# A change to a kernel

A Trainium2 kernel in Tile for eight cores. Each change is traced through the code before it is run; then its result is given, and at the end why.

## The inputs

From the reference program:

~~~python
D_MODEL = 2048
BATCH = 1
SEQ = 256
DEPTH = 2
N_A_LAYERS = max(1, DEPTH // 2)
N_B_LAYERS = DEPTH - N_A_LAYERS
D_SGU = D_MODEL
SGU_CHUNK = 128
SGU_GROUPS = 16
SGU_GROUP_DIM = D_SGU // SGU_GROUPS
HEAD_DIM = 128
N_HEADS = D_MODEL // HEAD_DIM
MOBA_BLOCK = 256
MOBA_TOPK = 3
Q_CHUNK = 8
D_FF = -(-8 * D_MODEL // (3 * 256)) * 256
EPS = 1e-6
kernel_name = "yoco_sgu_moba_hybrid"
_drawn_inputs = setup_float32
def setup_float32(seed: int = 0) -> dict:
    key = jax.random.key(0)
    ks = iter(jax.random.split(key, 32))
    f32 = jnp.float32
    nrm = lambda shape, scale: jax.random.normal(next(ks), shape, f32) * scale
    gain = lambda shape: 1.0 + 0.02 * jax.random.normal(next(ks), shape, f32)
    return {
        "x": jax.random.normal(next(ks), (BATCH, SEQ, D_MODEL), f32),
        "a_norm": gain((N_A_LAYERS, D_MODEL)),
        "a_w_in": nrm((N_A_LAYERS, D_MODEL, 2 * D_SGU), D_MODEL ** -0.5),
        "a_ln_g": gain((N_A_LAYERS, D_SGU)),
        "a_ln_b": nrm((N_A_LAYERS, D_SGU), 0.02),
        "a_w_s": nrm((N_A_LAYERS, SGU_GROUPS, SGU_CHUNK, SGU_CHUNK), SGU_CHUNK ** -0.5),
        "a_b_s": gain((N_A_LAYERS, SGU_GROUPS, SGU_CHUNK)),
        "a_w_out": nrm((N_A_LAYERS, D_SGU, D_MODEL), D_SGU ** -0.5),
        "kv_norm": gain((D_MODEL,)),
        "w_k": nrm((D_MODEL, D_MODEL), D_MODEL ** -0.5),
        "w_v": nrm((D_MODEL, D_MODEL), D_MODEL ** -0.5),
        "k_norm": gain((HEAD_DIM,)),
        "b_norm": gain((N_B_LAYERS, D_MODEL)),
        "b_w_q": nrm((N_B_LAYERS, D_MODEL, D_MODEL), D_MODEL ** -0.5),
        "b_q_norm": gain((N_B_LAYERS, HEAD_DIM)),
        "b_w_o": nrm((N_B_LAYERS, D_MODEL, D_MODEL), D_MODEL ** -0.5),
        "ffn_norm": gain((DEPTH, D_MODEL)),
        "ffn_w_gate": nrm((DEPTH, D_MODEL, D_FF), D_MODEL ** -0.5),
        "ffn_w_up": nrm((DEPTH, D_MODEL, D_FF), D_MODEL ** -0.5),
        "ffn_w_down": nrm((DEPTH, D_FF, D_MODEL), D_FF ** -0.5),
    }
def setup_float32(seed=0):
    import zlib
    import numpy as np
    out = dict(_drawn_inputs(seed))
    spreads = {}
    factors = {'a_norm': 3.049,
     'a_ln_g': 7.11,
     'a_ln_b': 6.998,
     'a_b_s': 4.636,
     'kv_norm': 8.0,
     'k_norm': 8.0,
     'b_norm': 8.0,
     'b_q_norm': 8.0,
     'ffn_norm': 3.37}
    for name, (base, spread) in spreads.items():
        noise = np.random.default_rng([zlib.crc32(name.encode()), seed]).standard_normal(out[name].shape)
        drawn = base * np.exp(spread * noise) if base else spread * noise
        out[name] = __import__('jax').numpy.asarray(drawn.astype(out[name].dtype))
    for name, factor in factors.items():
        out[name] = (out[name] * factor).astype(out[name].dtype)
    return out
def setup_inputs():
    return {k: jnp.asarray(v).astype(jnp.bfloat16) for k, v in setup_float32(0).items()}
~~~

## The kernel

This version passes the check below.

~~~python
from concourse import mybir, bass, masks
CORES = ("core_a", "core_b", "hbm")
EPS = 1e-6
def input_shard_spec():
    return {
        "a_ln_g": (None, CORES),
        "a_ln_b": (None, CORES),
        "a_w_s": (None, CORES, None, None),
        "a_b_s": (None, CORES, None),
        "a_w_out": (None, None, CORES),
        "w_k": (None, CORES),
        "w_v": (None, CORES),
        "b_w_q": (None, None, CORES),
        "b_w_o": (None, None, CORES),
        "ffn_norm": (None, CORES),
        "ffn_w_gate": (None, None, CORES),
        "ffn_w_up": (None, None, CORES),
    }
def kernel(tc, ins, outs):
    nc = tc.nc
    BF, F32, HF = mybir.dt.bfloat16, mybir.dt.float32, mybir.dt.float16
    A = mybir.ActivationFunctionType
    O = mybir.AluOpType
    X = mybir.AxisListType.X
    ET = mybir.EngineType
    CH = (0, 1)
    RSQ = 2048 ** -0.5
    import contextlib
    with contextlib.ExitStack() as es:
        wp = es.enter_context(tc.sbuf_pool(name="wp", bufs=1))
        sp = es.enter_context(tc.sbuf_pool(name="sp", bufs=2))
        mm = es.enter_context(tc.psum_pool(name="mm", bufs=4))
        tr = es.enter_context(tc.psum_pool(name="tr", bufs=2))
        st = es.enter_context(tc.psum_pool(name="st", bufs=2))
        es.enter_context(tc.manual_schedule(engines={ET.PE, ET.Activation, ET.DVE, ET.Pool, ET.SP}))
        win_t = wp.tile([128, 8192], BF, name="win")
        win = win_t[:].rearrange("p (k c) -> p k c", c=512)
        wout = wp.tile([128, 16, 256], BF, name="wout")
        gu = wp.tile([128, 16, 1408], BF, name="gu")
        dn = wp.tile([128, 12288], BF, name="dn")
        qh = wp.tile([128, 12288], BF, name="qh")
        wo = wout
        qkv = qh[:].rearrange("p (k c) -> p k c", c=768)
        x_t = wp.tile([128, 6144], BF, name="x_t")
        xn0 = wp.tile([128, 2048], BF, name="xn0")
        aa_t = wp.tile([128, 4096], BF, name="aa_t")
        hg = [x_t[:, 0:6144].rearrange("p (r i s) -> p r i s", r=8, i=6), qh[:, 0:6144].rearrange("p (r i s) -> p r i s", r=8, i=6)]
        dn0 = dn[:].rearrange("p (i c) -> p i c", c=2048)
        dn1 = dn[:].rearrange("p (r i c) -> p r i c", r=8, i=6)
        ag1 = [wp.tile([128, 8, 2, 128], BF, name=f"ag1_{c}") for c in CH]
        ag2 = [wp.tile([128, 8, 2, 128], BF, name=f"ag2_{c}") for c in CH]
        ag3 = [wp.tile([128, 8, 2, 128], BF, name=f"ag3_{c}") for c in CH]
        aa = [aa_t[:, c * 2048:(c + 1) * 2048].rearrange("p (j r f) -> p j r f", j=2, r=8) for c in CH]
        part_ = [win_t[:, 4096 + c * 2048:4096 + (c + 1) * 2048].rearrange("p (j r f) -> p j r f", j=2, r=8) for c in CH]
        wf = win_t[:, 0:4096].bitcast(F32)
        su_, gl_ = [wf[:, q * 768:(q + 1) * 768].rearrange("p (i s) -> p i s", i=6) for q in range(2)]
        pe_ = wf[:, 1536:2048].rearrange("p (h k) -> p h k", h=2)
        ga = [t[:].rearrange("p r i f -> p r (i f)") for t in ag3]
        bnr = [wp.tile([128, 8, 6], F32, name=f"bnr{c}") for c in CH]
        srow = [[wp.tile([8, 128], F32, name=f"srow{k}_{c}") for c in CH] for k in range(3)]
        ident = wp.tile([128, 128], BF, name="ident")
        idf = wp.tile([128, 128], F32, name="idf")
        ones = wp.tile([128, 128], BF, name="ones")
        onesf = wp.tile([128, 128], F32, name="onesf")
        tri = wp.tile([128, 128], F32, name="tri")
        cmask = wp.tile([128, 128], BF, name="cmask")
        masks.make_identity(nc, ident[:])
        warm = gu[:, 15, 0:512]
        nc.vector.memset(warm, 1.0)
        for _ in range(14):
            wps = st.tile([128, 512], F32, name="wps", tag="st")
            nc.tensor.matmul(wps[:], lhsT=warm[:, 0:128], rhs=warm, start=True, stop=True)
        nc.vector.memset(onesf[:], 1.0)
        nc.vector.memset(ones[:], 1.0)
        shared = [qh, x_t, *ag1, *ag2, *ag3, aa_t, *bnr, *srow[0], *srow[1], *srow[2]]
        NS = 40
        cc = es.enter_context(tc.collective(replica_groups=[list(range(8))], shared_outs=[t[:] for t in shared], sems=NS))
        sems = list(cc.sems)
        def bcast(dst, src, tens, pat="R p i s -> S p R i s", kind="repeat"):
            sem = sems.pop(0)
            inc = cc.remote_dma_broadcast_einops(dst, src, remote_sem=sem, **{kind: pat})
            cc.wait_inc(sem, inc, acquire=[dst])
        masks.make_identity(nc, idf[:])
        mh = wp.tile([128, 4], F32, name="mh")
        nc.vector.memset(mh[:], -0.5)
        def rsqrt(o, i, n=1):
            nc.gpsimd.tensor_tensor(o, i, mh[:, 0:n], O.pow)
        def bcast_row(r):
            d = sp.tile([128, 128], F32, name="dg", tag="w5", bufs=3)
            nc.vector.tensor_scalar(d[:], idf[:], r, None, O.mult)
            rp = st.tile([128, 512], F32, name="rp", tag="st")
            nc.tensor.matmul(rp[:, 0:128], lhsT=onesf[:], rhs=d[:], start=True, stop=True)
            return rp
        masks.make_causal_mask(nc, cmask[:], -1e30)
        nc.gpsimd.memset(tri[:], 1.0)
        nc.gpsimd.affine_select(out=tri[:], in_=tri[:], compare_op=O.is_ge, fill=0.0, base=0, pattern=[[1, 128]], channel_multiplier=-1)
        x = ins["x"][0]
        nc.scalar.preload_act_table(A.Gelu_apprx_tanh)
        xn = [xn0[:], x_t[:, 0:2048]]
        for h in range(2):
            nc.sync.dma_start(out=xn[0][:, h * 1024:(h + 1) * 1024], in_=x[0:128, h * 1024:(h + 1) * 1024])
        pid = nc.sync.partition_id()
        G = wp.tile([54, 128], BF, name="G")
        rowv = lambda a: a.rearrange("(r f) -> r f", f=128)
        nc.scalar.dma_start(out=G[0:16, :], in_=rowv(ins["a_norm"][0]))
        ws = wp.tile([128, 2, 128], BF, name="ws")
        lng = wp.tile([128, 256], BF, name="lng")
        lnb = wp.tile([128, 256], BF, name="lnb")
        bsr = wp.tile([1, 256], BF, name="bsr")
        def late_loads(part):
            if part == 0:
                nc.gpsimd.dma_start(out=ws[:], in_=ins["a_w_s"][0].rearrange("g t s -> t g s"))
                nc.gpsimd.dma_start(out=G[48:52, :], in_=ins["ffn_norm"].rearrange("l (r f) -> (l r) f", f=128))
                nc.gpsimd.dma_start(out=bsr[:], in_=ins["a_b_s"][0].flatten().unsqueeze(0))
                return
            nc.gpsimd.dma_start(out=lng[:], in_=ins["a_ln_g"][0].partition_broadcast(128))
            nc.gpsimd.dma_start(out=lnb[:], in_=ins["a_ln_b"][0].partition_broadcast(128))
            nc.gpsimd.dma_start(out=G[16:32, :], in_=rowv(ins["b_norm"][0]))
            nc.gpsimd.dma_start(out=G[32:48, :], in_=rowv(ins["kv_norm"]))
            nc.gpsimd.dma_start(out=G[52:53, :], in_=rowv(ins["k_norm"]))
            nc.gpsimd.dma_start(out=G[53:54, :], in_=rowv(ins["b_q_norm"][0]))
        kview = lambda a: a.rearrange("(k p) c -> p k c", p=128)
        xown = [wp.tile([128, 256], BF, name=f"xown{c}") for c in CH]
        wlist = []
        def wd(o, i):
            d = nc.sync.dma_start(out=o, in_=i)
            if len(wlist) >= 4:
                tc.add_manual_dep(d.ins, wlist[-4].ins.name,
                                  mybir.DependencyInfo(mybir.DependencyClass.Sync, mybir.DependencyReason.DATA), reason="weight queue depth")
            wlist.append(d)
        def load_k(dst, src, step):
            for k in range(0, 16, step):
                wd(dst[:, k:k + step, :], src[:, k:k + step, :])
        wi = kview(ins["a_w_in"][0])
        for k in range(0, 16, 4):
            if k == 12:
                wd(xn[1], x[128:256, :])
            for h in range(2):
                wd(win[:, k:k + 4, h * 256:(h + 1) * 256],
                                  wi[:, k:k + 4, bass.ds(pid * 256 + h * 2048, 256)])
        for c in CH:
            wd(xown[c][:], x[c * 128:(c + 1) * 128, bass.ds(pid * 256, 256)])
        load_k(wout, kview(ins["a_w_out"][0]), 4)
        def load_gu(l):
            g, u = kview(ins["ffn_w_gate"][l]), kview(ins["ffn_w_up"][l])
            for (lo, hi), (ul, uh) in (((0, 256), (0, 320)), ((256, 704), (320, 704))):
                st_ = 4 if hi == 256 else 2
                for k in range(0, 16, st_):
                    wd(gu[:, k:k + st_, lo:hi], g[:, k:k + st_, lo:hi])
                    wd(gu[:, k:k + st_, 704 + ul:704 + uh], u[:, k:k + st_, ul:uh])
        load_gu(0)
        for i in range(6):
            n = 128 if i < 5 else 64
            for h in range(2):
                wd(dn0[0:n, i, h * 1024:(h + 1) * 1024], ins["ffn_w_down"][0][bass.ds(pid * 704 + i * 128, n), h * 1024:(h + 1) * 1024])
        for j, w in enumerate((ins["b_w_q"][0], ins["w_k"], ins["w_v"])):
            wv = kview(w)
            for k in range(0, 16, 4):
                wd(qkv[:, k:k + 4, j * 256:(j + 1) * 256], wv[:, k:k + 4, :])
        gT = wp.tile([128, 54], F32, name="gT")
        an, bn, kvn, fn, kg, qg = gT[:, 0:16], gT[:, 16:32], gT[:, 32:48], gT[:, 48:52], gT[:, 52:53], gT[:, 53:54]
        def gains(lo, hi):
            p = tr.tile([128, 1024], BF, name="gtp", tag="tr")
            nc.tensor.transpose(p[:, 0:hi], G[0:hi, :], ident[0:hi, 0:hi])
            nc.vector.tensor_copy(gT[:, lo:hi], p[:, lo:hi])
        xT, rsn, rsb, cmp_ = [None, None], [None, None], [None, None], [None, None]
        rr_ = [None, None]
        def stage0_ss(c):
            ss = sp.tile([128, 2], F32, name="ss")
            junk = ag3[c][:].rearrange("p r i s -> p (r i s)")
            nc.scalar.activation(junk[:, 0:1024], xn[c][:, 0:1024], A.Square, scale=RSQ, accum_out=ss[:, 0:1])
            nc.vector.scalar_tensor_tensor(junk[:, 1024:2048], xn[c][:, 1024:2048], 1.0 / 2048, xn[c][:, 1024:2048], O.mult, O.mult, accum_out=ss[:, 1:2])
            m = sp.tile([128, 1], F32, name="rm")
            nc.vector.scalar_tensor_tensor(m[:], ss[:, 0:1], EPS, ss[:, 1:2], O.add, O.add)
            r = sp.tile([128, 1], F32, name="rr")
            rsqrt(r[:], m[:])
            rr_[c] = r
        def stage0(c):
            r = rr_[c]
            if c == 0:
                gains(0, 16)
            db = sp.tile([128, 128], BF, name="db")
            nc.vector.tensor_scalar(db[:], ident[:], r[:], None, O.mult)
            xT[c] = x_t[:, 2048 + c * 2048:2048 + (c + 1) * 2048].bitcast(HF).rearrange("p (k s) -> p k s", k=16)
            for h in range(4):
                p = tr.tile([128, 4, 128], F32, name="xtp", tag="tr")
                for k in range(4):
                    nc.tensor.matmul(p[:, k, :], lhsT=xn[c][:, (h * 4 + k) * 128:(h * 4 + k + 1) * 128], rhs=db[:], start=True, stop=True)
                if h % 2 == 0:
                    nc.vector.tensor_tensor(xT[c][:, h * 4:h * 4 + 4, :], p[:],
                                            an[:, h * 4:h * 4 + 4].unsqueeze(2).to_broadcast([128, 4, 128]), O.mult)
                else:
                    for k in range(4):
                        nc.scalar.activation(xT[c][:, h * 4 + k, :], p[:, k, :], A.Copy, scale=an[:, h * 4 + k:h * 4 + k + 1])
            rb = sp.tile([128, 1], BF, name="rb")
            nc.vector.tensor_copy(rb[:], r[:])
            rf = sp.tile([128, 1], F32, name="rf")
            nc.vector.tensor_copy(rf[:], rb[:])
            nc.vector.reciprocal(rf[:], rf[:])
            rsn[c] = wp.tile([128, 1], F32, name=f"rsn{c}")
            nc.vector.tensor_tensor(rsn[c][:], rf[:], r[:], O.mult)
        def stage0b(c):
            rp = bcast_row(rsn[c][:])
            rsb[c] = wp.tile([128, 128], F32, name=f"rsb{c}")
            nc.vector.tensor_copy(rsb[c][:], rp[:, 0:128])
        uT, vv, xo = [None] * 2, [None] * 2, [None] * 2
        def stage1(c):
            up = mm.tile([128, 512], F32, name="up", tag="mm")
            vp = mm.tile([128, 512], F32, name="vp", tag="mm")
            for k in range(16):
                f = dict(start=k == 0, stop=k == 15)
                for m in range(2):
                    nc.tensor.matmul(up[:, m * 128:(m + 1) * 128], lhsT=win[:, k, m * 128:(m + 1) * 128], rhs=xT[c][:, k, :],
                                     start=k == 0 and m == 0, stop=k == 15 and m == 1)
                nc.tensor.matmul(vp[:, 0:256], lhsT=xT[c][:, k, :], rhs=win[:, k, 256:512], **f)
                if k == 4:
                    stage0b(c)
                if k == 10 and c == 0:
                    stage0_ss(1)
                if k % 4 == 3 and k < 15:
                    yield "pe", 1.05
            vv[c] = sp.tile([128, 256], F32, name=f"vv{c}", tag="vv")
            nc.scalar.activation(vv[c][:], vp[:, 0:256], A.Gelu_apprx_tanh, scale=rsn[c][:])
            bs = sp.tile([128, 6], F32, name="bs")
            nc.vector.bn_stats(bs[:], vv[c][:])
            bcast(bnr[c][:], bs[:], bnr[c], "R p f -> S p R f")
            ut = sp.tile([128, 256], F32, name="ut", tag="w1", bufs=2)
            nc.vector.tensor_tensor(ut[:].rearrange("p (m s) -> p m s", m=2), up[:, 0:256].rearrange("p (m s) -> p m s", m=2),
                                    rsb[c][:].unsqueeze(1).to_broadcast([128, 2, 128]), O.mult)
            uT[c] = sp.tile([128, 256], F32, name=f"uT{c}", tag="uT")
            nc.scalar.activation(uT[c][:], ut[:], A.Gelu_apprx_tanh)
            yield "pe", 1.05
            yield "lat", 3.7
            yield from stage_mix(c)
        xg = [None] * 2
        def make_xg(c, r, gain):
            xg[c] = sp.tile([128, 2, 128], F32, name=f"xg{c}", tag=f"xg{c}", bufs=1)
            for m in range(2):
                nc.vector.tensor_scalar(xg[c][:, m, :], r[:, m, :], gain[:, m:m + 1], None, O.mult)
        def own_x(c):
            p = tr.tile([128, 2, 128], BF, name="xop", tag="tr")
            for m in range(2):
                nc.tensor.transpose(p[:, m, :], xown[c][:, m * 128:(m + 1) * 128], ident[:])
            xo[c] = sp.tile([128, 2, 128], F32, name=f"xo{c}", tag=f"xr{c}")
            nc.vector.tensor_copy(xo[c][:], p[:])
            make_xg(c, xo[c], fn[:, 0:2])
        wT = wp.tile([128, 2, 128], BF, name="wT")
        def setup_ws():
            p = tr.tile([128, 2, 128], BF, name="wsp", tag="tr")
            for g in range(2):
                nc.tensor.transpose(p[:, g, :], ws[:, g, :], ident[:])
            nc.vector.tensor_tensor(wT[:], p[:], tri[:].unsqueeze(1).to_broadcast([128, 2, 128]), O.mult)
        def stage_mix(c):
            mp = mm.tile([128, 512], F32, name="mp", tag="mm")
            for g in range(2):
                nc.tensor.matmul(mp[:, g * 128:(g + 1) * 128], lhsT=ones[0:1, :], rhs=bsr[:, g * 128:(g + 1) * 128], start=g == 0, stop=False)
            ag = sp.tile([128, 2], F32, name="ag")
            nc.vector.bn_aggr(ag[:], bnr[c][:])
            rs = sp.tile([128, 1], F32, name="rs")
            nc.vector.tensor_scalar(ag[:, 1:2], ag[:, 1:2], EPS, None, O.add)
            rsqrt(rs[:], ag[:, 1:2])
            t = sp.tile([128, 256], F32, name="nt", tag="w1", bufs=2)
            nc.vector.scalar_tensor_tensor(t[:], vv[c][:], ag[:, 0:1], lng[:], O.subtract, O.mult)
            n = sp.tile([128, 256], HF, name="nn", tag="w3", bufs=3)
            nc.vector.scalar_tensor_tensor(n[:], t[:], rs[:], lnb[:], O.mult, O.add)
            yield "lat", 1.3
            for g in range(2):
                nc.tensor.matmul(mp[:, g * 128:(g + 1) * 128], lhsT=n[:, g * 128:(g + 1) * 128], rhs=wT[:, g, :], start=False, stop=g == 1)
            y = sp.tile([128, 2, 128], BF, name="y", tag="snd", bufs=4)
            nc.vector.tensor_tensor(y[:].rearrange("p g t -> p (g t)"), mp[:, 0:256], uT[c][:], O.mult)
            bcast(ag1[c][:], y[:], ag1[c])
            yield "pe", 0.2
        mb, rn = [None] * 2, [None] * 2
        def stats(c, r, srow_c, nat=False):
            yield "lat", 0.8
            sq = sp.tile([128, 2, 128], BF, name="sq", tag="w3", bufs=3)
            nc.scalar.activation(sq[:], r[:], A.Square, scale=RSQ)
            p = st.tile([128, 512], F32, name="sqp", tag="st")
            for m in range(2):
                nc.tensor.matmul(p[0:1, 0:128], lhsT=ones[:, 0:1], rhs=sq[:, m, :], start=m == 0, stop=m == 1)
            rr = sp.tile([1, 128], F32, name="srs")
            nc.vector.tensor_copy(rr[:], p[0:1, 0:128])
            bcast(srow_c[:], rr[:], srow_c, "R p f -> S (R p) f")
            yield "lat", 4.5
            p = st.tile([128, 512], F32, name="rsp", tag="st")
            nc.tensor.matmul(p[:, 0:1], lhsT=srow_c[:], rhs=onesf[0:8, 0:1], start=True, stop=True)
            m = sp.tile([128, 1], F32, name="rm")
            nc.vector.tensor_scalar(m[:], p[:, 0:1], EPS, None, O.add)
            rn[c] = sp.tile([128, 1], F32, name="rn")
            rsqrt(rn[c][:], m[:])
            if nat:
                mb[c] = sp.tile([128, 2], F32, name="mb")
                nc.vector.tensor_scalar(mb[c][:, 0:1], m[:], EPS, None, O.mult)
                nc.vector.tensor_tensor(mb[c][:, 1:2], m[:], rn[c][:], O.mult)
            yield "lat", 1.2
            rp = bcast_row(rn[c][:])
            rsb[c] = sp.tile([128, 128], F32, name="rsb_")
            nc.vector.tensor_copy(rsb[c][:], rp[:, 0:128])
            yield "pe", 0.3
            yield "set", ("rsb", c)
        xr = [None] * 2
        def stage_out(c, w, src, dst, gain, srow_c, name, res):
            pm = []
            s = sp.tile([128, 2, 128], BF, name="sx", tag="snd", bufs=4)
            for m in range(2):
                p = mm.tile([128, 512], F32, name="op", tag="mm")
                pm.append(p)
                for k in range(16):
                    nc.tensor.matmul(p[:, 0:128], lhsT=w[:, k, m * 128:(m + 1) * 128],
                                     rhs=src[:, k // 2, k % 2, :], start=k == 0, stop=k == 15)
                nc.vector.scalar_tensor_tensor(s[:, m, :], p[:, 0:128], gain[:, m:m + 1], xg[c][:, m, :], O.mult, O.add)
                if m == 0:
                    yield "pe", 1.05
            bcast(dst[:], s[:], dst)
            r = sp.tile([128, 2, 128], F32, name=f"{name}{c}", tag=f"xr{c}")
            for m in range(2):
                nc.vector.tensor_tensor(r[:, m, :], pm[m][:, 0:128], res[:, m, :], O.add)
            xr[c] = r
            yield "pe", 1.05
            yield "clear", ("rsb", c)
            yield "spawn", stats(c, r, srow_c)
        hT = [None] * 2
        def stage_gu(c, src, srow_c, l):
            h = hT[c] = sp.tile([128, 6, 128], BF, name="hT")
            su = su_
            ga_ = gl_
            def evac(i, p):
                P = 128 if i < 5 else 64
                g = sp.tile([128, 128], F32, name="sc", tag="w5", bufs=3)
                nc.vector.tensor_tensor(g[0:P, :], p[0:P, 0:128], rsb[c][0:P, :], O.mult)
                t = sp.tile([128, 128], F32, name="tt")
                nc.scalar.activation(t[0:P, :], g[0:P, :], A.Tanh, scale=0.5)
                if i < 5:
                    nc.vector.tensor_tensor(su[64:128, i, :], p[0:64, 128:256], rsb[c][0:64, :], O.mult)
                    nc.vector.tensor_tensor(su[0:64, i + 1, :], p[64:128, 128:256], rsb[c][64:128, :], O.mult)
                else:
                    nc.vector.tensor_tensor(su[0:64, 0, :], p[64:128, 0:128], rsb[c][64:128, :], O.mult)
                nc.vector.scalar_tensor_tensor(ga_[0:P, i, :], t[0:P, :], 1.0, g[0:P, :], O.add, O.mult)
                if i > 0:
                    nc.vector.scalar_tensor_tensor(h[0:P, i, :], ga_[0:P, i, :], 0.5, su[0:P, i, :], O.mult, O.mult)
                if i == 5:
                    nc.vector.scalar_tensor_tensor(h[:, 0, :], ga_[:, 0, :], 0.5, su[:, 0, :], O.mult, O.mult)
                if l == 0 and not c:
                    pass
                if l == 1 and i in (2, 4):
                    bcast(hg[c][:, :, i - 1:i + 1, :], h[:, i - 1:i + 1, :], qh)
                if l == 1 and i == 5:
                    bcast(hg[c][:, :, 0, :], h[:, 0, :], qh, "R p s -> S p R s")
                    bcast(hg[c][0:64, :, 5, :], h[0:64, 5, :], qh, "R p s -> S p R s")
            todo = []
            for i in range(6):
                if l == 0 and c == 0:
                    yield "at", (0, 23.0, 26.0, 31.0, 33.0, 35.0)[i]
                p = mm.tile([128, 512], F32, name="gp", tag="mm")
                cols = (i * 128, 768 + i * 128) if i < 5 else (640,)
                for m, lo in enumerate(cols):
                    for k in range(16):
                        nc.tensor.matmul(p[:, m * 128:(m + 1) * 128], lhsT=gu[:, k, lo:lo + 128],
                                         rhs=src[:, k // 2, k % 2, :], start=k == 0, stop=k == 15)
                todo.append((i, p))
                if ("rsb", c) in flags:
                    for a in todo:
                        evac(*a)
                    todo = []
                elif i == 1:
                    yield "pe", 2.1
                    yield "wait", ("rsb", c)
                    for a in todo:
                        evac(*a)
                    todo = []
                    continue
                yield "pe", 2.1 if i < 5 else 1.05
            assert not todo
        def stage_down0(c):
            h = hT[c]
            part = part_[c]
            for j in range(2):
                for b in range(2):
                    p = mm.tile([128, 512], F32, name="dp", tag="mm")
                    for r in range(4):
                        m = 2 * (4 * b + r) + j
                        for i in (1, 2, 3, 4, 5, 0):
                            K = 128 if i < 5 else 64
                            nc.tensor.matmul(p[:, r * 128:(r + 1) * 128], lhsT=dn0[0:K, i, m * 128:(m + 1) * 128], rhs=h[0:K, i, :],
                                             start=i == 1, stop=i == 0)
                    dst = part[:, j, 4 * b:4 * b + 4, :].rearrange("p r s -> p (r s)")
                    if b == 0:
                        nc.scalar.activation(dst, p[:], A.Copy)
                    else:
                        nc.scalar.activation(dst[:, 0:256], p[:, 0:256], A.Copy)
                        nc.vector.tensor_copy(dst[:, 256:512], p[:, 256:512])
                    if b == 1:
                        bcast(aa[c][:, j, :, :], part[:, j, :, :], aa[c], "R p S f -> S p R f", "rearrange")
                    yield "pe", 1.6
        def stage_sum0(c, dst, srow_c):
            r = sp.tile([128, 2, 128], F32, name=f"x2_{c}", tag=f"xr{c}")
            s = sp.tile([128, 2, 128], BF, name="sx", tag="snd", bufs=4)
            for j in range(2):
                red = sp.tile([128, 128], F32, name="red", tag="w5", bufs=3)
                nc.vector.tensor_reduce(red[:], aa[c][:, j, :, :].rearrange("p r s -> p s r"), X, O.add)
                nc.vector.tensor_tensor(s[:, j, :], red[:], xr[c][:, j, :], O.add)
                nc.vector.tensor_tensor(r[:, j, :], red[:], xr[c][:, j, :], O.add)
                if j == 0:
                    yield "lat", 1.6
            bcast(dst[:], s[:], dst)
            xr[c] = r
            make_xg(c, r, fn[:, 2:4])
            yield "clear", ("rsb", c)
            yield "spawn", stats(c, r, srow_c, True)
        kT = wp.tile([128, 2, 256], HF, name="kT")
        vN = wp.tile([128, 2, 256], BF, name="vN")
        qT, rq = [None] * 2, [None] * 2
        QKG = wp.tile([128, 1], F32, name="QKG")
        sk = [0]
        def scale_qkv():
            if sk[0] == 0:
                nc.vector.tensor_scalar(QKG[:], qg, kg, 128 ** -0.5, O.mult, O.mult)
            for k in range(sk[0], sk[0] + 2):
                if k < 16:
                    nc.vector.tensor_scalar(qkv[:, k, 0:256], qkv[:, k, 0:256], bn[:, k:k + 1], None, O.mult)
                    nc.vector.tensor_scalar(qkv[:, k, 256:512], qkv[:, k, 256:512], kvn[:, k:k + 1], None, O.mult)
                    nc.scalar.activation(qkv[:, k, 512:768], qkv[:, k, 512:768], A.Copy, scale=kvn[:, k:k + 1])
            sk[0] += 2
        def stage_qkv(c, src):
            yield "wait", "scaled"
            p = mm.tile([128, 4, 128], F32, name="qp", tag="mm")
            for m in range(4):
                for k in range(16):
                    nc.tensor.matmul(p[:, m, :], lhsT=qkv[:, k, m * 128:(m + 1) * 128], rhs=src[:, k // 2, k % 2, :], start=k == 0, stop=k == 15)
                if m < 3:
                    yield "pe", 1.05
            sq = sp.tile([128, 4, 128], BF, name="qsq", bufs=1)
            nc.scalar.activation(sq[:], p[:], A.Square, scale=128 ** -0.5)
            yield "pe", 1.05
            pv = mm.tile([128, 512], F32, name="pv", tag="mm")
            for k in range(16):
                nc.tensor.matmul(pv[:, 0:256], lhsT=src[:, k // 2, k % 2, :], rhs=qkv[:, k, 512:768], start=k == 0, stop=k == 15)
                if k == 7:
                    yield "pe", 1.05
            yield "pe", 1.05
            p2 = st.tile([128, 512], F32, name="qp2", tag="st")
            for m in range(4):
                nc.tensor.matmul(p2[:, m:m + 1], lhsT=sq[:, m, :], rhs=ones[:, 0:1], start=True, stop=True)
            yield "wait", ("rsb", c)
            t = sp.tile([128, 4], F32, name="qt", bufs=1)
            nc.vector.tensor_scalar(t[:], p2[:, 0:4], mb[c][:, 0:1], None, O.add)
            rq[c] = sp.tile([128, 4], F32, name="rq")
            rsqrt(rq[c][:], t[:], 4)
            ks = sp.tile([128, 2, 128], F32, name="ks", bufs=1)
            nc.scalar.activation(ks[:], p[:, 2:4, :], A.Copy, scale=QKG[:])
            qT[c] = sp.tile([128, 2, 128], HF, name="qT")
            nc.vector.tensor_tensor(qT[c][:], p[:, 0:2, :], rsb[c][:].unsqueeze(1).to_broadcast([128, 2, 128]), O.mult)
            nc.scalar.activation(vN[:, c, :], pv[:, 0:256], A.Copy, scale=rn[c][:])
            dk = sp.tile([128, 2, 128], F32, name="dk", bufs=1)
            for h in range(2):
                nc.vector.tensor_scalar(dk[:, h, :], idf[:], rq[c][:, 2 + h:3 + h], None, O.mult)
            nc.vector.tensor_scalar(rq[c][:, 0:2], rq[c][:, 0:2], mb[c][:, 1:2], None, O.mult)
            yield "lat", 1.5
            kb = st.tile([128, 512], F32, name="kb", tag="st")
            nc.tensor.matmul(kb[:, 0:256], lhsT=onesf[:], rhs=dk[:], start=True, stop=True)
            nc.vector.tensor_tensor(kT[:, :, c * 128:(c + 1) * 128], kb[:, 0:256].rearrange("p (h s) -> p h s", h=2), ks[:], O.mult)
            yield "pe", 0.5
            yield "set", ("kT", c)
            yield "lat", 0.6
        def stage_attn(c):
            nk = c + 1
            s = tr.tile([128, 2, nk * 128], F32, name="sp", tag="tr")
            for h in range(2):
                for k in range(nk):
                    d = k == c
                    nc.tensor.matmul(s[:, h, k * 128:(k + 1) * 128], lhsT=qT[c][:, h, :], rhs=kT[:, h, k * 128:(k + 1) * 128], start=True, stop=not d)
                    if d:
                        nc.tensor.matmul(s[:, h, k * 128:(k + 1) * 128], lhsT=ident[:], rhs=cmask[:], start=False, stop=True)
            nm = sp.tile([128, 2], F32, name="nm")
            nc.vector.tensor_reduce(nm[:], s[:], X, O.max, negate=True)
            nc.vector.tensor_tensor(nm[:], nm[:], rq[c][:, 0:2], O.mult)
            pe = pe_
            rs = sp.tile([128, 2], F32, name="rsum")
            for h in range(2):
                nc.scalar.activation(pe[:, h, 0:nk * 128], s[:, h, :], A.Exp, bias=nm[:, h:h + 1], scale=rq[c][:, h:h + 1], accum_out=rs[:, h:h + 1])
            ri = sp.tile([128, 2], F32, name="ri")
            nc.vector.reciprocal(ri[:], rs[:])
            pb = sp.tile([128, 2, 256], BF, name="pb", bufs=1)
            for h in range(2):
                nc.vector.tensor_scalar(pb[:, h, 0:nk * 128], pe[:, h, 0:nk * 128], ri[:, h:h + 1], None, O.mult)
            yield "lat", 2.2
            pp = tr.tile([128, 2, nk, 128], BF, name="pp", tag="tr")
            for h in range(2):
                for k in range(nk):
                    nc.tensor.transpose(pp[:, h, k, :], pb[:, h, k * 128:(k + 1) * 128], ident[:])
            pT = sp.tile([128, 2, nk, 128], BF, name=f"pT{c}", bufs=1)
            nc.vector.tensor_copy(pT[:], pp[:])
            yield "lat", 0.6
            o = tr.tile([128, 512], F32, name="ov", tag="tr")
            for h in range(2):
                for k in range(nk):
                    nc.tensor.matmul(o[:, h * 128:(h + 1) * 128], lhsT=vN[:, k, h * 128:(h + 1) * 128], rhs=pT[:, h, k, :], start=k == 0, stop=k == nk - 1)
            ob = sp.tile([128, 2, 128], BF, name="ob", tag="snd", bufs=4)
            nc.vector.tensor_copy(ob[:].rearrange("p g t -> p (g t)"), o[:, 0:256])
            bcast(ag1[c][:], ob[:], ag1[c])
            yield "pe", 0.3
        x3n = [None] * 2
        def x3nat(c, r):
            p = tr.tile([128, 512], F32, name="x3p", tag="tr")
            for m in range(2):
                nc.tensor.transpose(p[:, m * 128:(m + 1) * 128], r[:, m, :], idf[:])
            x3n[c] = sp.tile([128, 256], F32, name=f"x3n{c}", tag="vv")
            nc.scalar.activation(x3n[c][:], p[:, 0:256], A.Copy)
        def stage_down1(c):
            p = mm.tile([128, 512], F32, name="fp", tag="mm")
            for i in (1, 2, 3, 4, 0, 5):
                K = 128 if i < 5 else 64
                for r in range(8):
                    nc.tensor.matmul(p[:, 0:256], lhsT=hg[c][0:K, r, i, :], rhs=dn1[0:K, r, i, :], start=i == 1 and r == 0, stop=i == 5 and r == 7)
                yield "pe", 1.05
            f = sp.tile([128, 256], BF, name="fin", tag="snd", bufs=4)
            nc.vector.tensor_tensor(f[:], p[:, 0:256], x3n[c][:], O.add)
            bcast(ga[c], f[:], ga[c], "R p f -> S p R f")
            nc.sync.dma_start(out=outs[0][0][c * 128:(c + 1) * 128, :], in_=ga[c].rearrange("p r f -> p (r f)"))
        flags = set()
        def weave(threads):
            now, live = 0.0, []
            for pr, g in enumerate(threads):
                live.append([0.0, pr, g, None])
            while live:
                ok = [t for t in live if t[3] is None or t[3] in flags]
                assert ok, "weave: every thread waits"
                rdy = [t for t in ok if t[0] <= now + 0.15]
                if not rdy:
                    now = min(t[0] for t in ok)
                    continue
                t = min(rdy, key=lambda t: t[1])
                t[3] = None
                try:
                    what, v = next(t[2])
                except StopIteration:
                    live.remove(t)
                    continue
                if what == "pe":
                    now += v
                    t[0] = now
                elif what == "lat":
                    t[0] = now + v
                elif what == "at":
                    t[0] = max(now, v)
                elif what == "set":
                    flags.add(v)
                elif what == "clear":
                    flags.discard(v)
                elif what == "wait":
                    t[3] = v
                elif what == "spawn":
                    live.append([now, t[1] - 10, v, None])
        LAG = 3.3
        def chain(c):
            if c == 0:
                yield "at", 6.5
            yield from stage1(c)
            if c == 0:
                yield "set", "s1"
            yield "lat", LAG
            if c == 1:
                nc.scalar.preload_act_table(A.Tanh)
            yield from stage_out(c, wout, ag1[c], ag2[c], fn[:, 0:2], srow[0][c], "x1_", xo[c])
            if c == 1:
                load_k(wo, kview(ins["b_w_o"][0]), 4)
            yield "lat", LAG
            yield from stage_gu(c, ag2[c], srow[0][c], 0)
            yield "set", ("gu0", c)
            if c == 1:
                load_gu(1)
            yield "lat", 1.0
            yield "at", 45.0
            yield from stage_down0(c)
            if c == 1:
                dd = ins["ffn_w_down"][1]
                for r in range(8):
                    wd(dn1[:, r, 0:5, :], dd[r * 704:r * 704 + 640, bass.ds(pid * 256, 256)].rearrange("(i p) c -> p i c", p=128))
                    wd(dn1[0:64, r, 5, :], dd[r * 704 + 640:r * 704 + 704, bass.ds(pid * 256, 256)])
            yield "lat", 1.8
            yield from stage_sum0(c, ag3[c], srow[1][c])
            yield "lat", LAG
            yield from stage_qkv(c, ag3[c])
            yield "wait", ("kT", 0)
            yield from stage_attn(c)
            yield "lat", LAG
            yield from stage_out(c, wo, ag1[c], ag2[c], fn[:, 2:4], srow[2][c], "x3_", xr[c])
            yield "lat", LAG
            yield from stage_gu(c, ag2[c], srow[2][c], 1)
            x3nat(c, xr[c])
            yield "lat", LAG
            yield from stage_down1(c)
        late_loads(0)
        stage0_ss(0)
        late_loads(1)
        stage0(0)
        def chainB():
            yield "at", 10.7
            stage0(1)
            yield "pe", 1.2
            yield from chain(1)
        def side():
            yield "at", 12.0
            gains(16, 54)
            setup_ws()
            own_x(0)
            own_x(1)
            yield "pe", 0.4
        def scaler():
            yield "at", 49.0
            for _ in range(8):
                scale_qkv()
                yield "lat", 0.9
            yield "set", "scaled"
        weave([chain(0), chainB(), side(), scaler()])
~~~

## The check

Each version is built for the chip and then run in the instruction-level simulator with its race detector on. The run must end, and the outputs must be finite and agree with the reference within bounds. A version can fail by a data race, a semaphore race, a deadlock, NaN or inf, wrong values, a read of memory that it has not written, or a refusal by the build. The simulator fills memory that was never written with NaN and refuses most reads of bytes that still belong to an earlier tile. Tile gives a tile its slot at its first write; tiles of one tag take their slots in the order in which the code first writes them, while other ready work may be reordered; a deadlock over slots is found when the kernel is built.

## Change 1, to the kernel above

~~~diff
--- before.py
+++ after.py
@@ -292,7 +292,7 @@
                 mb[c] = sp.tile([128, 2], F32, name="mb")
                 nc.vector.tensor_scalar(mb[c][:, 0:1], m[:], EPS, None, O.mult)
                 nc.vector.tensor_tensor(mb[c][:, 1:2], m[:], rn[c][:], O.mult)
-            yield "lat", 1.2
+            yield "lat", 1.5
             rp = bcast_row(rn[c][:])
             rsb[c] = sp.tile([128, 128], F32, name="rsb_")
             nc.vector.tensor_copy(rsb[c][:], rp[:, 0:128])
@@ -322,6 +322,7 @@
         hT = [None] * 2
         def stage_gu(c, src, srow_c, l):
             h = hT[c] = sp.tile([128, 6, 128], BF, name="hT")
+            nc.gpsimd.memset(h[64:128, 5, :], 0.0)
             su = su_
             ga_ = gl_
             def evac(i, p):
@@ -346,7 +347,7 @@
                     bcast(hg[c][:, :, i - 1:i + 1, :], h[:, i - 1:i + 1, :], qh)
                 if l == 1 and i == 5:
                     bcast(hg[c][:, :, 0, :], h[:, 0, :], qh, "R p s -> S p R s")
-                    bcast(hg[c][0:64, :, 5, :], h[0:64, 5, :], qh, "R p s -> S p R s")
+                    bcast(hg[c][:, :, 5, :], h[:, 5, :], qh, "R p s -> S p R s")
             todo = []
             for i in range(6):
                 if l == 0 and c == 0:
@@ -380,8 +381,7 @@
                     for r in range(4):
                         m = 2 * (4 * b + r) + j
                         for i in (1, 2, 3, 4, 5, 0):
-                            K = 128 if i < 5 else 64
-                            nc.tensor.matmul(p[:, r * 128:(r + 1) * 128], lhsT=dn0[0:K, i, m * 128:(m + 1) * 128], rhs=h[0:K, i, :],
+                            nc.tensor.matmul(p[:, r * 128:(r + 1) * 128], lhsT=dn0[:, i, m * 128:(m + 1) * 128], rhs=h[:, i, :],
                                              start=i == 1, stop=i == 0)
                     dst = part[:, j, 4 * b:4 * b + 4, :].rearrange("p r s -> p (r s)")
                     if b == 0:
@@ -509,9 +509,8 @@
         def stage_down1(c):
             p = mm.tile([128, 512], F32, name="fp", tag="mm")
             for i in (1, 2, 3, 4, 0, 5):
-                K = 128 if i < 5 else 64
                 for r in range(8):
-                    nc.tensor.matmul(p[:, 0:256], lhsT=hg[c][0:K, r, i, :], rhs=dn1[0:K, r, i, :], start=i == 1 and r == 0, stop=i == 5 and r == 7)
+                    nc.tensor.matmul(p[:, 0:256], lhsT=hg[c][:, r, i, :], rhs=dn1[:, r, i, :], start=i == 1 and r == 0, stop=i == 5 and r == 7)
                 yield "pe", 1.05
             f = sp.tile([128, 256], BF, name="fin", tag="snd", bufs=4)
             nc.vector.tensor_tensor(f[:], p[:, 0:256], x3n[c][:], O.add)
@@ -554,7 +553,7 @@
         LAG = 3.3
         def chain(c):
             if c == 0:
-                yield "at", 6.5
+                yield "at", 8.5
             yield from stage1(c)
             if c == 0:
                 yield "set", "s1"
@@ -570,7 +569,7 @@
             if c == 1:
                 load_gu(1)
             yield "lat", 1.0
-            yield "at", 45.0
+            yield "at", 46.5
             yield from stage_down0(c)
             if c == 1:
                 dd = ins["ffn_w_down"][1]
@@ -591,23 +590,24 @@
             yield "lat", LAG
             yield from stage_down1(c)
         late_loads(0)
+        nc.gpsimd.memset(dn0[64:128, 5, :], 0.0)
         stage0_ss(0)
         late_loads(1)
         stage0(0)
+        setup_ws()
         def chainB():
-            yield "at", 10.7
+            yield "at", 12.7
             stage0(1)
-            yield "pe", 1.2
+            yield "pe", 2.4
             yield from chain(1)
         def side():
-            yield "at", 12.0
+            yield "at", 18.0
             gains(16, 54)
-            setup_ws()
             own_x(0)
             own_x(1)
             yield "pe", 0.4
         def scaler():
-            yield "at", 49.0
+            yield "at", 58.0
             for _ in range(8):
                 scale_qkv()
                 yield "lat", 0.9
~~~

### Trace

1. Hunks in order.
- `stats`: a weave latency goes from 1.2 to 1.5.
- `stage_gu`: a Pool memset of `h[64:128, 5, :]`, now the first write of tag `hT` (two slots).
- `evac`: the slice 5 broadcast carries 128 partitions.
- `stage_down0` and `stage_down1`: K becomes 128 for i=5, reading `dn0`/`dn1`, `h` and `hg` rows 64-127.
- `chain`: 6.5→8.5 and 45.0→46.5.
- Before the weave: a Pool memset of `dn0[64:128, 5, :]`, and `setup_ws()` moved there from `side`.
- `chainB` 10.7→12.7 and 1.2→2.4; `side` 12→18; `scaler` 49→58.

2. Who writes rows 64-127 of the layer 0 operands? The load for i=5 has n = 64, so it fills rows 0-63. The new memset fills rows 64-127 of columns 10240-12287, disjoint from that load. `h[64:128,5,:]` comes from the new memset; `evac(5)` has P = 64 and writes `h[0:64,5,:]` only. The extra products are 0·0. PE reads after Pool are tracked dependencies of the tiles. A Pool memset in SBUF is legal. Closed.

3. What does `dn1[64:128, r, 5, :]` hold? Its columns are r·1536+1280 to r·1536+1535.
- r=0: 1280-1535, `dn0` i=0, a full 128-row load.
- r=3: 5888-6143, i=2, also full.
- r=5: 8960-9215, i=4, full.
- r=6: 10496-10751 and r=7: 12032-12287, both inside the zeroed i=5 rows.

The layer 1 loads do not overwrite these rows: they write i 0-4 in full and `dn1[0:64, r, 5, :]`. All are finite and written within the same tile `dn`. The stationary partner `hg[c][64:128, r, 5, :]` is zero from every rank, since each layer 1 `h` gets its own memset and the broadcast sends all 128 rows. Zero times finite adds zero.

4. Is the wider broadcast safe at the receiver? For c=0 it lands in `x_t` columns r·768+640 to r·768+767. These held `xn[1]` and `xT`, last read in `stage0(1)` and stage 1 respectively, far earlier. For c=1 it lands in `qh`, whose qkv reads precede layer 1 gate/up. The other slices already land across all 128 partitions of the same buffers, issued earlier in the same `evac` series, and so require the same remote progress. `cc.wait_inc(sem, inc, acquire=[dst])` takes the returned `inc` and the wider `dst`, covering the new PE read. The number of broadcasts is unchanged, so no semaphore is added.

5. Can the earlier first write of `hT` block? Four tiles use two slots: layer 0 c0, c1, layer 1 c0, c1. Layer 1 c0 needs the matmuls of `stage_down0(0)`, already emitted in the same chain; c1 likewise. Pool waits there on PE work that precedes it and depends on no later Pool instruction. The write of `h[0:64,5]` by VectorE touches other partitions. Closed.

6. Does the later `side` leave `xg` or `xo` as None? Weave by hand: chain 0 runs stage 1 from 8.5 to 12.7, then latency to 16.4. chainB emits `stage0(1)` at 12.7, after `stage0_ss(1)` at k=10; 2.4 brings 15.1. Its stage 1 gives 16.15, 17.2 (chain 0 emits the first half of mix, due 18.5), 18.25, 19.3. Chain 0 finishes mix at 19.5, due 22.8; chainB is due 23.2. `side` runs at 19.5 and ends at 19.9, before `stage_out(0)`. `fn` from `gains(16, 54)` precedes `own_x`. `wT` now precedes both mixes; `ws` was requested by `late_loads(0)`, and `tri` and `ident` earlier still. Closed.

7. `su_` and `gl_` are single buffers for both chunks: `su[64:128,0]` from i=0 is read at i=5. Can chunk 1 evacuate in between? Chain 0: `stage_out` ends at 24.9, gate/up starts at 28.2, i=0 to 30.3, i=1 to 32.4. `stats(0)` is due at 25.7, 30.2, 31.8 and sets the flag at 32.7. Chain 0 then stays ready: i=2 to 34.8, 36.9, 39.0, 40.05. chainB, lower in priority, starts `stage_out(1)` only after that. Its gate/up starts at 45.45, its evacuation at about 54. In layer 1 no "at" applies, so chunk 0 stays ready once its evacuation starts. The values stay apart.

8. Tag `mm` has four slots. Mix 0 with stage 1 of chunk 1 holds three. Gate/up of chunk 1 holds i=0 while `stage_down0(0)` emits four tiles, each evacuated in its own step. qkv holds at most two per chunk, and `stage_out` two. No fifth tile is first written before the instructions that free one are emitted.

9. Does the later scaler strand anything? Chain 0 waits on "scaled" from about 61.75; the scaler is timed, so some thread is always able to proceed. It gets two rounds around `stage_gu(1)`'s end, then the rest after `stage_down0(1)` at about 71. The flag is set before either qkv. `qsq`, `ks` and `dk` have one buffer. Chunk 0 has priority and emits its squares' readers without a latency between; its 1.5 gap before `kb` is shorter than chunk 1's several microseconds of qkv matmuls. `rn` and `rsb_` each rotate after the previous user's readers are emitted. Closed.

10. Accumulation flags: `stop=i == 0` and `start=i == 1` are unchanged, and M and the output columns stay the same. The Trainium skill's PSUM page ties `has_written` to output quadrants and columns, so a larger K changes nothing there.

11. Nothing found survives. The riskiest new access is the read of `dn1[64:128, r, 5, :]`, left over from layer 0; it is closed by full `dn0` rows or the new memset, times the zero in `h`. A pass is expected, with residual risk in schedule-dependent remote ordering.

Verdict before the run: it passes the check (chance of passing: 86 in 100).

### Result

The version passed the check.

## Why change 1 passed

A near version read memory that it had not written, or went out of bounds:

~~~text
concourse.bass_interp.WorkerFailure: Worker process crashed during simulation: 1 (exit code 1), 2 (exit code 1), 3 (exit code 1), 4 (exit code 1), 5 (exit code 1), 6 (exit code 1), 7 (exit code 1), 8 (exit code 1)
Worker 1 raised RuntimeError: Attempt to read data for sbuf tensor wT_266 (id: 43) accessed memory that's uninitialized
(The other workers' errors are in this exception's `raised`, and on stderr.)
~~~

From that version to this one:

~~~diff
--- before.py
+++ after.py
@@ -595,4 +595,5 @@
         late_loads(1)
         stage0(0)
+        setup_ws()
         def chainB():
             yield "at", 12.7
@@ -603,5 +604,4 @@
             yield "at", 18.0
             gains(16, 54)
-            setup_ws()
             own_x(0)
             own_x(1)
~~~

The easiest place to break is `wT`. `setup_ws()` writes it, and the second half of `stage_mix` reads it as `rhs=wT[:, g, :]`. The code emits instructions in the order of `weave`, so a tile must be written in that order before it is read.

The near version left `setup_ws()` in `side`, behind `yield "at", 18.0`. By the printed times, chain 0 emits the first half of mix at 17.2 and is due again at 18.5. At 18.25 chainB and `side` are both ready, and chainB has the better priority, so it runs its last stage 1 step to 19.3. Chain 0 is then ready and also outranks `side`, so it emits the `wT` matmuls at 19.3. `side` comes only at 19.5. The message, "sbuf tensor wT_266 ... uninitialized", fits that read. It prints no instruction pair, but only `stage_mix` reads `wT`, and mix 1 is emitted after `side`, so the read is mix 0's.

With `setup_ws()` straight after `stage0(0)`, before `weave` starts, the write precedes every mix whatever the model times are. Its own inputs are earlier still: `ws` is loaded in `late_loads(0)`, and `tri` and `ident` are built before that. In the kernel before the change, `side` at 12.0 ran at 16.1, ahead of chain 0's second half due at 16.35.

On a chip. No chip run of this version is shown, and a pass in the simulator leaves that open.

The trace in hindsight. The forecast was right. Step 6 decided it: its times put the first mix's end at 19.5 and `side` after it, and it noted that "`wT` now precedes both mixes". The near version's message confirms that this order matters.

Step 9 is false in "It gets two rounds around `stage_gu(1)`'s end". Recounted, gate/up of chunk 1 ends at 63.7 and the scaler gets one round there. It is due again at 64.6, when chainB, due at 64.7 and within the 0.15 slack, goes first into `stage_down0(1)`, which runs to about 71.3. The other seven rounds follow; "scaled" is still set before either qkv.

The pass settles, for the simulator, step 11's doubt over remote ordering and the `dn1` read.

To carry over. When start times in a hand-written emission schedule are moved, recompute the emission order by priority as well as time, and check that each tile set up in a low-priority thread is still written before the first read by a higher-priority one.
